# A change to a kernel

A Trainium2 kernel in raw Bass. Each change is traced through the code before it is run; then its result is given, and at the end why.

## The inputs

From the reference program:

~~~python
D_MODEL = 1024
BATCH = 1
SEQ = 256
DEPTH = 2
DEC_BATCH = 8
DEC_SEQ = 1
PAST_LEN = 2048
PAGE_SIZE = 128
N_AB_LAYERS = (DEPTH + 1) // 2
N_C_LAYERS = DEPTH // 2
CHUNK = 64
GLA_HEADS = 4
GLA_DK = D_MODEL // 2 // GLA_HEADS
GLA_DV = D_MODEL // GLA_HEADS
GLA_KEY = GLA_HEADS * GLA_DK
GLA_VAL = GLA_HEADS * GLA_DV
GLA_RANK = 16
GLA_NORMALIZER = 16.0
SSD_INNER = D_MODEL
SSD_HEADDIM = 64
SSD_HEADS = SSD_INNER // SSD_HEADDIM
SSD_STATE = 128
SSD_GROUPS = 2
SSD_CONV = 4
SSD_CONV_DIM = SSD_INNER + 2 * SSD_GROUPS * SSD_STATE
HG_EXPAND = 128
HG_HEADS = D_MODEL // HG_EXPAND
HG_F = HG_HEADS * HG_EXPAND
HG_I = D_MODEL
HG_DI = HG_I // HG_HEADS
N_EXPERTS = 16
N_GROUPS = 4
EXPERTS_PER_GROUP = N_EXPERTS // N_GROUPS
TOP_K = 2
D_FF_EXPERT = 512
ALPHA = (2 * DEPTH) ** 0.25
BETA = (8 * DEPTH) ** -0.25
EPS = 1e-5
AB_SPLITS = (GLA_KEY, GLA_KEY, GLA_VAL, GLA_VAL, GLA_RANK, SSD_INNER, SSD_CONV_DIM, SSD_HEADS)
AB_IN = sum(AB_SPLITS)
C_IN = sum(C_SPLITS)
~~~

The reference program's inputs, by name, type and shape:

~~~text
x_prompt: float32 [1, 256, 1024]
x_sample: float32 [8, 1, 1024]
state_gla: float32 [1, 8, 4, 128, 256]
state_ssd: float32 [1, 8, 16, 128, 64]
state_conv: float32 [1, 8, 3, 1536]
state_hgrn: float32 [1, 8, 8, 128, 128]
w_in_ab: float32 [1, 1024, 5664]
w_gk2: float32 [1, 16, 512]
b_gk2: float32 [1, 512]
gla_norm_w: float32 [1, 256]
conv_w: float32 [1, 4, 1536]
conv_b: float32 [1, 1536]
dt_bias: float32 [1, 16]
a_log: float32 [1, 16]
d_skip: float32 [1, 16]
ssd_norm_w: float32 [1, 1024]
w_out_ab: float32 [1, 2048, 1024]
w_in_c: float32 [1, 1024, 4096]
lower_bounds: float32 [2, 1024]
hg_norm_w: float32 [1, 128]
w_out_c: float32 [1, 1024, 1024]
router_w: float32 [1024, 16]
router_bias: float32 [16]
w_gate: float32 [2, 16, 1024, 512]
w_up: float32 [2, 16, 1024, 512]
w_down: float32 [2, 16, 512, 1024]
ln1_w: float32 [2, 1024]
ln1_b: float32 [2, 1024]
ln2_w: float32 [2, 1024]
ln2_b: float32 [2, 1024]
~~~

## The kernel

This version passes the check below. Parts that the changes do not touch are left out, as marked.

~~~python
import itertools
from contextlib import ExitStack
import concourse.bass as bass
from concourse import mybir
F32 = mybir.dt.float32
ALU = mybir.AluOpType
ACT = mybir.ActivationFunctionType
AX = mybir.AxisListType.X
P = 128
D = 1024
DC = D // P
NP = 256
# ... lines 13 to 21 left out
E_N, E_G, E_K, FF = 16, 4, 2, 512
# ... lines 23 to 26 left out
QUADS = E_N // E_G
ROWS = P // E_G
DCAP = NB // 2
PCAP = ROWS - DCAP
# ... lines 31 to 33 left out
BIG = 1.0e30
# ... lines 35 to 41 left out
C_POINTS = [12] + [(DC * 12 + sum(C_FEED) * h + at) // DC
                   for h in range(8) for at in (sum(C_FEED[:4]), sum(C_FEED[:7]), sum(C_FEED))]
ROUTER_W = 32
VEC_N = V_N + DC * ROUTER_W + E_N + 8
# ... lines 46 to 57 left out
AB_POINTS = [AB_GLA] + [(DC * AB_GLA + HEAD_POINTS[2] * h + at) // DC for h in range(4) for at in HEAD_POINTS]
# ... lines 59 to 69 left out
def trunk_program(nc, ins, outs):
# ... lines 71 to 78 left out
    with ExitStack() as ctx:
        def sb(name, shape, dt=F32):
            return ctx.enter_context(nc.sbuf_tensor(name, shape, dt))
        sems = {}
        def sem(name):
            if name not in sems:
                sems[name] = ctx.enter_context(nc.semaphore(name))
            return sems[name]
        bank = [ctx.enter_context(nc.psum_tensor(f"bank{i}", [P, 512], F32)) for i in range(8)]
        ring = sb("ring", [P, SLOTS, SLOT_W])
        xT = sb("xT", [P, DC, T])
        A = sb("A", [P, AB_CHUNKS, T])
        W = sb("W", [P, 10880])
        ident = sb("ident", [P, P])
        ones = sb("ones", [P, P])
        mean_ones = sb("mean_ones", [P, P])
        causal = sb("causal", [P, P])
        restart = sb("restart", [P, NP])
        vecs = sb("vecs", [P, VEC_N])
        cols = vecs[:, 0:V_N]
        router = vecs[:, V_N:V_N + DC * ROUTER_W].rearrange("p (c e) -> p c e", e=ROUTER_W)
        rbias = vecs[:, V_N + DC * ROUTER_W:V_N + DC * ROUTER_W + E_N]
        dskip = vecs[:, V_N + DC * ROUTER_W + E_N:VEC_N]
        small = sb("small", [16, 4])
        lbc = sb("lbc", [P, 3, 8])
        score = sb("score", [P, 3, E_N])
# ... lines 105 to 111 stand in the diff
        iota = sb("iota", [P, ROWS])
        over = sb("over", [P, 1], mybir.dt.int32)
        eps_col = sb("eps_col", [P, 1])
        spread = sb("spread", [P, 3072])
        XB = spread[:, :].rearrange("p (b n) -> p b n", n=512)
        def area(base, *shape):
            n = 1
            for s in shape:
                n *= s
            assert base + n <= W.shape[1]
            v = W[:, base:base + n]
            if len(shape) == 2:
                v = v.rearrange("p (a b) -> p a b", a=shape[0])
            if len(shape) == 3:
# ... lines 126 to 160 left out
        MOE_HALVES = 6 * E_N
# ... lines 162 to 176 left out
        def half_index(q, i, half, g):
            return QUAD_HALVES * q + 8 * i + 4 * half + g
        def expert_half(layer, q, i, half, g):
            return home_of(HOMES[layer][half_index(q, i, half, g)]).rearrange("p (c n) -> p c n", c=4)
        def expert_ready(eng, layer, q, i, half):
            n = halves_read(layer, q, i, half) - 1
            eng.wait_ge(sem(f"moe_filled{n % FILLS}"), 64 * (n // FILLS + 1))
        def halves_read(layer, q, i, half):
            return 6 * (QUADS * layer + q) + 2 * i + half + 1
# ... lines 186 to 195 left out
        class Steps:
            def __init__(self, eng, name):
                self.eng, self.sem, self.n = eng, sem(name), 0
            def add(self, ins):
                ins.then_inc(self.sem, 1)
                self.n += 1
            def settle(self):
                self.eng.wait_ge(self.sem, self.n)
            def run(self, ins):
                self.add(ins)
                self.settle()
# ... lines 207 to 217 left out
        BLOCK_PARTS = (slice(0, P), slice(P, T))
# ... lines 219 to 234 left out
        def gathered(eng, affine, i, n):
            eng.wait_ge(sem("gather_ready"), 4 * n + (i + 1))
            for c in (2 * i, 2 * i + 1):
                at = 8 * (n // QUADS) + c
                done = affine(xg[:, c, :, 0:PCAP],
                              gather_bank(i)[:, c % 2 * 8 * PCAP:(c % 2 + 1) * 8 * PCAP].rearrange("p (r s) -> p r s", r=8),
                              cols[:, V_LN1W + at:V_LN1W + at + 1], cols[:, V_LN1B + at:V_LN1B + at + 1])
# ... lines 242 to 247 left out
        def _(sp):
# ... lines 249 to 264 left out
            def fill(n, src):
# ... lines 266 to 272 left out
            def fill_first(src):
                for half in range(2):
                    part = slice(HALF_W * half, HALF_W * (half + 1))
                    sp.dma_start(place_of(AB_IN0)[:, part], src[:, part]).then_inc(
                        sem("slot_filled0" if half else "first_filled"), 16)
# ... lines 278 to 291 left out
            def fill_expert(layer, k):
                q, r = divmod(k, QUAD_HALVES)
                i, r = divmod(r, 8)
                half, g = divmod(r, 4)
# ... lines 296 to 302 left out
                n = halves_read(layer, q, i, half) - 1
                sp.dma_start(home_of(home), src[:, HALF_W * half:HALF_W * (half + 1)]).then_inc(
# ... lines 305 to 310 left out
            def fill_over(layer):
                sp.wait_ge(sem("over_known"), layer + 1)
                flag = sp.value_load(over[0:1, 0:1], min_val=0, max_val=1)
                with sp.If(flag > 0):
                    sp.wait_ge(sem("moe_read"), MOE_HALVES // 4 * (layer + 1))
                    with sp.Fori(0, E_N) as e:
                        sp.wait_ge(sem("over_read"), E_N * layer + e + 1)
                        for i, src in enumerate(expert_views(layer, bass.ds(e, 1))):
                            sp.dma_start(ring[:, i, :], src).then_inc(sem(f"over_filled{i}"), 16)
                    sp.wait_ge(sem("over_read"), E_N * (layer + 1) + 1)
                if layer == 0:
                    with sp.If(flag < 1):
                        for i in range(3):
                            sp.sem_inc(sem(f"over_filled{i}"), 16 * E_N)
# ... lines 325 to 327 left out
            for g in range(11):
                if g:
                    fill(AB_IN0 + g, w_ab[g])
                if g == 1:
                    for i in range(2):
                        fill(GLA_ST0 + i, st_gla[i])
                if g == 2:
                    for i in range(2):
                        fill(SSD_ST0 + i, st_ssd[i])
            for g in range(4):
                fill(AB_OUT0 + g, w_oab[g])
            fill_experts(0)
            fill_over(0)
            for g in range(4):
                if g == 1:
                    sp.wait_ge(sem("norm_roots"), 2)
                fill(c_in(g), w_c[g])
            for i in range(2):
                fill(HG_ST0 + i, st_hgrn[i])
            for g in range(4, 8):
                fill(c_in(g), w_c[g])
            for g in range(2):
                fill(C_OUT0 + g, w_oc[g])
# ... lines 351 to 361 left out
        gkg = sb("gkg", [P, 4, T])
        decx = sb("decx", [P, 8, NB])
        glan_half = sb("glan_half", [P, 2])
# ... lines 365 to 374 left out
        pairs = area(9408, 2, 192)
# ... lines 376 to 404 left out
        hms = sb("hms", [P, 2, 4])
        READ = area(9248, 256)
        def query_columns(h):
            at = 5632 + 256 * (h % 2)
            return W[:, at:at + 258].rearrange("p (i x) -> p i x", x=129)[:, :, 0:P:32]
        def padded_query(h, b):
            at = 5632 + 256 * (h % 2) + 32 * b
            return W[:, at:at + 32]
# ... lines 413 to 426 left out
        def v_spread(layer, h, b):
            if layer == 0:
                return spread[:, 256 * b:256 * (b + 1)]
            at = 1024 * (h % 2) + 128 * b
            return spread[:, at:at + 128]
# ... lines 432 to 463 left out
        s_steps = W[:, 10544:10672]
        s_egd = s_steps.rearrange("p (h b) -> p b h", h=SSD_HEADS)
        dtT_rows = sb("dtT", [P, 3, T])
        dtT = dtT_rows[0:16]
        @block.gpsimd
        def _(pool):
            st = Steps(pool, "pool_steps")
            st.add(pool.memset(ident[:, :], 0.0))
            st.add(pool.memset(ones[:, :], 1.0))
            st.add(pool.memset(mean_ones[:, :], 1.0 / D))
            st.add(pool.memset(causal[:, :], 1.0))
            st.add(pool.memset(strict[:, :], 1.0))
            st.add(pool.memset(eps_col[:, :], EPS))
# ... lines 477 to 483 stand in the diff
            st.settle()
            st.add(pool.tensor_copy(iota[:, 0:PCAP], over_iota[:, 0:PCAP].bitcast(mybir.dt.int32)))
            st.add(pool.memset(iota[:, PCAP:ROWS], -1.0))
            st.add(pool.affine_select(out=ident[:, :], in_=ident[:, :], compare_op=ALU.not_equal, fill=1.0, base=0,
                                      pattern=[[-1, P]], channel_multiplier=1))
            st.add(pool.affine_select(out=causal[:, :], in_=causal[:, :], compare_op=ALU.is_ge, fill=0.0, base=0,
                                      pattern=[[1, P]], channel_multiplier=-1))
            st.add(pool.affine_select(out=strict[:, :], in_=strict[:, :], compare_op=ALU.is_ge, fill=0.0, base=-1,
                                      pattern=[[1, P]], channel_multiplier=-1))
            st.add(pool.memset(restart[:, :].rearrange("p (c t) -> p c t", t=C)[:, :, 0:1], 0.0))
            for i in range(2):
# ... lines 495 to 502 stand in the diff
            st.add(pool.memset(W[:, 5632:6144], 0.0))
            st.add(pool.memset(dtT_rows[:, :, :], 0.0))
            st.settle()
            pool.sem_inc(sem("consts_made"), 1)
            def store_prompt_state(layer, h, dv, dst_p):
                pool.wait_ge(sem("heads_states_ready"), 4 * layer + h + 1)
                pool.dma_start(dst_p[0, 0, h], ST[:, h % 2, NC - 1, 0:dv]).then_inc(
                    sem(f"heads_prompt_state_stored{h % 2}"), 16)
            def prompt_states_stored(heads):
                for i in range(2):
                    pool.wait_ge(sem(f"heads_prompt_state_stored{i}"), 16 * heads // 2)
            def spread_v(layer, h, dv):
                n = 4 * layer + h
# ... lines 516 to 520 left out
                at = 1024 * v_home(layer, h)
                pool.dma_start(spread[:, at:at + NB * dv],
                               v_rows[layer][h:h + 1].rearrange("o b v -> o (b v)").to_broadcast([P, NB * dv])).then_inc(
                    sem(f"heads_dec_spread{v_home(layer, h)}"), 16)
            def gate_head_gla(h):
# ... lines 526 to 530 left out
                st.settle()
# ... lines 532 to 534 left out
                st.settle()
# ... lines 536 to 540 left out
                st.settle()
# ... lines 542 to 559 left out
            def decay_ssd(h):
                g, half = h // 2, h % 2
                if h == 0:
                    pool.wait_ge(sem("steps_spread"), 16)
                slot_ready(pool, SSD_ST0 + half)
                for b in range(HALF * half, HALF * (half + 1)):
                    s = ssd_state(g, b)
                    st.add(pool.tensor_tensor(s, s, s_egd[:, b, 8 * g:8 * g + 8].rearrange("p (h o) -> p h o", o=1)
                                              .to_broadcast([P, 8, 64]), ALU.mult))
                st.settle()
# ... lines 570 to 587 left out
            pool.dma_start(s_steps, step_rows.rearrange("o h a -> o (h a)").to_broadcast([P, NB * SSD_HEADS])
                           ).then_inc(sem("steps_spread"), 16)
            def spread_eg(g):
                for i in range(2):
                    pool.dma_start(s_eg[64 * i:64 * i + 64, :].rearrange("p (j t) -> p j t", t=CS),
                                   eg_rows.rearrange("(g j i) t -> g i j t", g=2, i=2)[g:g + 1, i].to_broadcast([64, 4, CS])
                                   ).then_inc(sem("eg_spread"), 16)
            def spread_g(g):
                pool.dma_start(W[:, 0:2048], g_rows[g:g + 1].rearrange("g c h t -> g (c h t)").to_broadcast([P, 2048])
                               ).then_inc(sem("g_spread"), 16)
            def spread_x(g):
# ... lines 599 to 603 left out
                for i, (dst, b0, b1) in enumerate(((XB, 0, 6), (XB_LATE, 6, NB))):
                    pool.dma_start(dst.rearrange("p b n -> p (b n)"),
                                   xd_rows[g:g + 1, b0:b1].rearrange("g b n -> g (b n)").to_broadcast([P, 512 * (b1 - b0)])
# ... lines 607 to 642 left out
            def expert_start(layer):
                pool.wait_ge(sem("decode_inputs"), 2 * layer + 1)
                for g in range(E_G):
                    st.add(pool.tensor_copy(xg[:, :, g:2 * E_G:E_G, PCAP:ROWS],
                                            normed_decode.rearrange("p c (b i) -> p c b i", b=2)))
                st.settle()
# ... lines 649 to 663 left out
            st.settle()
# ... lines 665 to 685 left out
        def _(pe):
            pe.sem_inc(sem("over_read"), 1)
            def wake_clock(count):
                pe.wait_ge(sem("pool_steps"), 2)
                for i in range(count):
                    pe.matmul(bank[0][:, 0:P], ones[:, :], ones[:, :], start=True, stop=True)
            def project_small():
                pe.wait_ge(sem("w_small_loaded"), 16)
                for half in range(2):
                    pe.wait_ge(sem(f"x_loaded{half}"), 16)
                    for c in range(4 * half, 4 * half + 4):
# ... lines 697 to 730 left out
            def gated_heads(layer, nh, dv, qa, ka, va, v_ready, between, fill, tail=lambda: None):
# ... lines 732 to 746 left out
                def scores(h):
# ... lines 748 to 751 left out
                    for c in range(NC):
                        s = slice(c * C, (c + 1) * C)
# ... lines 754 to 756 left out
                    for i in range(NC // 2):
                        s = slice(i * P, (i + 1) * P)
                        tr = pe.transpose(bank[3][:, s], hb["EL"][:, s], ident[:, :])
                    tr.then_inc(sem("heads_k_turned"), 1)
                def update(h):
                    hb = head_area(h)
                    pe.wait_ge(sem("heads_kv_copied"), 3 * (H0 + h) + 3)
                    for c in range(NC):
                        rows = slice(C * (c % 2), C * (c % 2) + C)
# ... lines 766 to 768 left out
                def outputs(h):
# ... lines 770 to 774 left out
                    for i in range(2):
# ... lines 776 to 787 left out
                        else:
                            fill(h, 8)
# ... lines 790 to 818 left out
                for h in range(nh):
                    fill(h, 0)
                    if h + 1 < nh:
                        turn_v(h + 1)
                    fill(h, 1)
                    fill(h, 2)
                    if h >= 1:
                        turn_out(h - 1)
                    fill(h, 3)
                    if h + 1 < nh:
                        scores(h + 1)
                    fill(h, 4)
                    fill(h, 5)
                    fill(h, 6)
                    fill(h, 7)
                    outputs(h)
                    fill(h, 9)
                    if h + 1 < nh:
                        update(h + 1)
                    fill(h, 10)
                    fill(h, 11)
                tail()
                turn_out(nh - 1)
            def decays_token_major():
                pe.wait_ge(sem("dt_steps"), 2)
                t = bank[6]
                for c in range(NCS):
                    s = slice(c * CS, (c + 1) * CS)
# ... lines 847 to 849 left out
                for c in range(NCS):
                    mm = pe.matmul(t[:, 80 + 16 * c:96 + 16 * c],
                                   dtT[:, 1, (c + 1) * CS - 1:(c + 1) * CS].to_broadcast([16, P]), ident[0:16, 0:16],
# ... lines 853 to 861 left out
            for g in range(2):
# ... lines 863 to 866 left out
                for c in range(NCS):
                    s = slice(c * CS, (c + 1) * CS)
# ... lines 869 to 872 left out
                for c in range(NCS):
                    s = slice(c * CS, (c + 1) * CS)
                    for j in range(4):
                        pe.transpose(bank[1 + c][:, j * P:(j + 1) * P], A[:, XS0 + 4 * g + j, s], ident[:, :])
                for c in range(NCS):
                    s = slice(c * CS, (c + 1) * CS)
                    mm = pe.matmul(bank[4][:, c * P:(c + 1) * P], BT[:, s], CT[:, s], start=True, stop=True)
                mm.then_inc(sem("ssd_turned"), 1)
                def square_sums(of):
                    pe.wait_ge(sem("ssd_squared"), of + 1)
                    for j in range(4):
                        mm = pe.matmul(bank[3][:, 0:T], ones[:, :], s_sq[:, j, :], start=(j == 0), stop=(j == 3))
# ... lines 885 to 964 left out
            def norm_squares(k):
                if k % 2 == 0:
                    for c in range(DC):
                        pe.wait_ge(sem("norm_squares"), SQUARES * (k // 2) + c + 1)
                        mm = pe.matmul(square_bank(k)[:, 0:T], ones[:, :], lnsq[:, c, :], start=(c == 0), stop=(c == DC - 1))
                else:
                    for b, part in enumerate(BLOCK_PARTS):
                        for j, (c0, c1) in enumerate(SCATTER):
                            pe.wait_ge(sem("norm_squares"), SQUARES * (k // 2) + DC + 3 * b + j + 1)
                            for c in range(c0, c1):
                                mm = pe.matmul(square_bank(k)[:, part], ones[:, :], lnsq[:, c, part],
                                               start=(c == 0), stop=(c == DC - 1))
                mm.then_inc(sem("norm_sum"), 1)
            def experts(layer):
# ... lines 979 to 994 left out
                pe.wait_ge(sem("moe_logits"), 3 * layer + 2)
                for b, n in enumerate((P, P, NB)):
                    pe.matmul(bank[2][0:n, 288 + 16 * b:304 + 16 * b], logits4[:, b * P:b * P + n], quarter[:, :],
                              start=True, stop=False)
                    mm = pe.matmul(bank[2][0:n, 288 + 16 * b:304 + 16 * b], ones[:, 0:n], folded_bias[:, 0:E_N],
                                   start=False, stop=True)
                mm.then_inc(sem("moe_logits"), 1)
                for i in range(1, 4):
                    turn_tokens(i)
                def keep_clock(count):
                    for i in range(count):
                        pe.matmul(bank[0][:, 0:P], ident[:, :], causal[:, :], start=True, stop=True)
                stage_wait(pe, 3 * layer + 3)
# ... lines 1008 to 1014 stand in the diff
                L0 = QUADS * layer
                def gather(q):
                    for i in range(4):
                        if q == 1 and i == 0:
                            pe.wait_ge(sem("moe_slots"), 2 * layer + 2)
                            pe.wait_ge(sem("pt_copied"), 3 * (layer + 1))
                        if q >= 2 and i == 2:
                            pe.wait_ge(sem("moe_added"), 12 * (L0 + q - 1))
                        for c in range(2):
                            for b in range(2):
                                at = (2 * c + b) * E_G * PCAP
                                mm = pe.matmul(gather_bank(i)[:, at:at + E_G * PCAP],
                                               xtm[:, b, (2 * i + c) * P:(2 * i + c + 1) * P],
                                               SEL[:, q, b, :, 0:PCAP], start=True, stop=True)
                        mm.then_inc(sem("gather_ready"), 1)
                def gate_up(q, i):
                    for half in range(2):
                        expert_ready(pe, layer, q, i, half)
                        w = [expert_half(layer, q, i, half, g) for g in range(E_G)]
                        for b in range(2):
                            out = up_bank(b) if i else gate_bank(b)
                            for c in range(4 * half, 4 * half + 4):
                                if i == 0 and b == 0 and c % 2 == 0:
                                    pe.wait_ge(sem(f"xg_copied{c // 2 % 2}"), 2 * (L0 + q) + c // 4 + 1)
                                for g in range(E_G):
                                    mm = pe.matmul(out[ROWS * g:ROWS * (g + 1), :], xg[:, c, E_G * b + g, :], w[g][:, c % 4, :],
                                                   start=(c == 0), stop=(c == DC - 1))
                            if b == 0 and half == 1:
                                mm.then_inc(sem("block_done"), 1)
                        mm.then_inc(sem("moe_read"), 1)
                def turn_hidden(q, b):
                    pe.wait_ge(sem("moe_hidden"), 2 * (L0 + q) + b + 1)
                    for f in range(4):
                        tr = pe.transpose(gate_bank(b)[:, f * P:(f + 1) * P], hid[:, b, f * P:(f + 1) * P], ident[:, :])
                    tr.then_inc(sem("moe_turned"), 1)
                def down(q, i):
                    expert_ready(pe, layer, q, 2, i)
                    w = [expert_half(layer, q, 2, i, g) for g in range(E_G)]
# ... lines 1053 to 1063 left out
                def y_ready(q, b, half):
                    if b == 0:
                        pe.wait_ge(sem("y_copied0"), 2 * (L0 + q) + half + 1)
                    elif q + 1 == QUADS and half == 1:
                        pe.wait_ge(sem("y_copied_late"), layer + 1)
                    else:
                        pe.wait_ge(sem("y_copied1"), (2 * QUADS - 1) * layer + 2 * q + half + 1)
# ... lines 1071 to 1091 left out
                pe.wait_ge(sem("moe_slots"), 2 * layer + 1)
# ... lines 1093 to 1095 left out
                for q in range(QUADS):
                    gate_up(q, 0)
                    if q == 0:
                        turn_weights()
                        flag = pe.value_load(over[0:1, 0:1], min_val=0, max_val=1)
# ... lines 1101 to 1112 left out
                return flag
            def over_experts(layer, flag):
                E0 = E_N * layer
                with pe.If(flag > 0):
# ... lines 1117 to 1119 left out
                    for b in range(2):
                        tr = pe.transpose(bank[7][0:16, b * P:(b + 1) * P], rt[:, 6, b, :], ident[:, :])
                    tr.then_inc(sem("over_gates"), 1)
                    with pe.Fori(0, E_N) as e:
# ... lines 1124 to 1133 left out
                                    mm = pe.matmul(bank[2 * i + f % 2][:, 0:NP], over_slot(i, 8)[:, c, f * P:(f + 1) * P],
                                                   xT[:, c, 0:NP], start=(c == 0), stop=(c == DC - 1))
                            mm.then_inc(sem("over_gu"), 1)
                        pe.wait_ge(sem("over_filled2"), 16 * x + 16)
                        pe.wait_ge(sem("over_hidden"), 4 * x + 6)
                        for d in range(DC):
                            pe.wait_ge(sem("over_added"), DC * x + d + 1)
                            for f in range(4):
                                mm = pe.matmul(bank[4 + d % 2][:, 0:NP], over_slot(2, 8)[:, 4 * (d // 4) + f, (d % 4) * P:(d % 4 + 1) * P],
                                               oh_[:, f, :], start=(f == 0), stop=(f == 3))
                            mm.then_inc(sem("over_down"), 1)
                        pe.wait_ge(sem("over_down"), DC * x + DC)
                        pe.sem_inc(sem("over_read"), 1)
                    pe.wait_ge(sem("over_added"), DC * E_N * (layer + 1) + 2)
# ... lines 1148 to 1167 stand in the diff
                out_part(m, gla_half + ssd_half)
            residual_sum(0)
            norm_squares(0)
            pe.sem_inc(sem("stage_ended"), 1)
            over_flag = experts(0)
            finish_experts(0, over_flag)
            pe.sem_inc(sem("stage_ended"), 1)
            def project_c(m):
                n, i = c_in(m // 4), m % 4
                slot_ready(pe, n)
                if m >= 2:
                    pe.wait_ge(sem("in1_copied"), m - 1)
                for c in range(DC):
# ... lines 1181 to 1212 left out
            norm_squares(2)
# ... lines 1214 to 1218 left out
        def _(act):
# ... lines 1220 to 1227 left out
            def exps(layer, h):
# ... lines 1229 to 1233 left out
                st.settle()
# ... lines 1235 to 1289 left out
            def gated_heads(layer, nh, dv, between, fill, late_fill):
# ... lines 1291 to 1346 left out
                for h in range(nh):
                    if h + 1 < nh:
                        copy_v(h + 1)
                    fill(h, 0)
# ... lines 1351 to 1354 left out
                    fill(h, 1)
# ... lines 1356 to 1372 left out
            def copy_decays():
# ... lines 1374 to 1378 left out
                st.settle()
# ... lines 1380 to 1387 left out
            st.settle()
            act.sem_inc(sem("w_steps"), 1)
            for g in range(2):
                act.wait_ge(sem("ssd_turned"), 2 * g + 2)
                st.add(act.copy(s_btm[:, :, :], bank[4][:, 256:512].rearrange("p (c k) -> p c k", k=P)))
                st.settle()
# ... lines 1394 to 1403 left out
                st.settle()
# ... lines 1405 to 1428 left out
            def norm_part(k, bcol, after):
                act.preload_act_table_set("natural_log_exp_and_others")
                if k % 2 == 0:
                    for c in range(DC):
                        act.wait_ge(sem("norm_centered"), DC * (k // 2) + c + 1)
                        act.activation(lnsq[:, c, :], xT[:, c, :], ACT.Square, scale=D ** -0.5).then_inc(sem("norm_squares"), 1)
                else:
                    for b, part in enumerate(BLOCK_PARTS):
                        for j, (c0, c1) in enumerate(SCATTER):
                            act.wait_ge(sem("moe_added"), 48 * (k // 2) + 36 + 2 * (3 * b + j + 1))
                            act.activation(lnsq[:, c0:c1, part], xacc[:, c0:c1, part], ACT.Square, scale=D ** -0.5).then_inc(
                                sem("norm_squares"), 1)
# ... lines 1441 to 1451 left out
            def experts(layer):
                E0 = E_N * layer
# ... lines 1454 to 1456 left out
                st.settle()
# ... lines 1458 to 1482 left out
                def turned(q, b):
                    act.wait_ge(sem("moe_turned"), 2 * (L0 + q) + b + 1)
                    act.copy(hT[:, b, :], gate_bank(b)[:, :]).then_inc(sem("hT_copied"), 1)
# ... lines 1486 to 1505 left out
                flag = act.value_load(over[0:1, 0:1], min_val=0, max_val=1)
                for q in range(QUADS):
                    silu(q, 0)
                    silu(q, 1)
                    turned(q, 0)
# ... lines 1511 to 1513 left out
                    turned(q, 1)
# ... lines 1515 to 1518 left out
                with act.If(flag > 0):
                    with act.Fori(0, E_N) as e:
# ... lines 1521 to 1529 left out
                if layer == 0:
                    with act.If(flag < 1):
                        act.sem_inc(sem("over_sel"), E_N)
                        act.sem_inc(sem("over_silu"), 4 * E_N)
# ... lines 1534 to 1568 left out
        def _(dve):
            st = Steps(dve, "dve_steps")
            def tt(out, a, b, op):
                st.run(dve.tensor_tensor(out, a, b, op))
            dve.wait_ge(sem("consts_made"), 1)
            dve.tensor_reduce(quarter[:, :], ident[:, :].rearrange("p (q e) -> p e q", q=4)[:, 0:E_N, :], AX, ALU.add
# ... lines 1575 to 1580 left out
            dve.tensor_tensor(lbc[:, 2, :], cols[:, V_LB + 8:V_LB + 16], cols[:, V_LB:V_LB + 8], ALU.subtract
# ... lines 1582 to 1586 left out
            st.settle()
# ... lines 1588 to 1597 left out
            for c in range(NCS):
                s = slice(c * CS, (c + 1) * CS)
                st.add(dve.tensor_tensor_scan(dtT[:, 1, s], ones[0:16, 0:CS], dtT[:, 2, s], 0.0, ALU.mult, ALU.add))
            st.add(dve.tensor_copy(dtT[:, 1, NP:T], dtT[:, 2, NP:T]))
            st.settle()
            dve.sem_inc(sem("dt_steps"), 1)
            def conv_steps(i):
# ... lines 1605 to 1610 left out
                for k in range(3):
# ... lines 1612 to 1619 left out
                    st.settle()
# ... lines 1621 to 1636 left out
            def gated_heads(layer, nh, dv, qa, ka, ga, oa, scale, q_ready, fill):
                H0, J = 4 * layer, dv // P
                v4 = lambda t: t.rearrange("p (c t) -> p c t", t=C)
                def prep(h):
# ... lines 1641 to 1643 left out
                    st.add(dve.tensor_tensor(v4(hb["E1"]), G4, G4[:, :, C // 2 - 1:C // 2].to_broadcast([P, NC, C]),
                                             ALU.subtract))
                    st.add(dve.tensor_tensor(v4(hb["EL"]), G4[:, :, C - 1:C].to_broadcast([P, NC, C]), G4, ALU.subtract))
                    st.settle()
                    dve.sem_inc(sem("heads_g_scanned"), 1)
                def prods(h):
# ... lines 1650 to 1657 left out
                    st.settle()
# ... lines 1659 to 1662 left out
                def mask(h):
# ... lines 1664 to 1666 left out
                    for k in range(2):
                        rows = slice(C * k, C * k + C)
                        st.add(dve.tensor_tensor(SC_BLOCKS[rows, NC // 2 * (h % 2):NC // 2 * (h % 2 + 1), rows],
                                                 score_bank(layer)[rows, 0:P].rearrange("p (i t) -> p i t", t=C),
                                                 causal[rows, rows].rearrange("p (o t) -> p o t", o=1)
                                                 .to_broadcast([C, NC // 2, C]), ALU.mult))
                    st.settle()
# ... lines 1674 to 1687 left out
                def decode(h, half):
                    if half == 0:
                        dve.wait_ge(sem("heads_decayed"), H0 + h + 1)
                        dve.wait_ge(sem(f"heads_dec_spread{v_home(layer, h)}"), 16 * v_loads(layer, h))
                    for b in range(4 * half, 4 * half + 4):
# ... lines 1693 to 1696 left out
                def sums(h):
                    n = H0 + h
                    for i, squares in enumerate((HSQ, READ)):
                        dve.wait_ge(sem("heads_squared"), 2 * n + i + 1)
                        red = dve.tensor_reduce(hms[:, h % 2, 2 * i:2 * i + 2 - i],
                                                squares[:, 0:(2 - i) * dv].rearrange("p (i v) -> p i v", v=dv), AX, ALU.add)
                        st.add(red)
                    st.settle()
                    dve.sem_inc(sem("heads_sums"), 1)
                def scaled(h):
# ... lines 1707 to 1711 left out
                    st.settle()
# ... lines 1713 to 1725 left out
                for h in range(nh):
# ... lines 1727 to 1731 left out
                    fill(h, "first")
                    if h >= 1:
                        place_reads(h - 1)
                    fill(h, "scores")
# ... lines 1736 to 1742 left out
                    fill(h, "late")
# ... lines 1744 to 1748 left out
                    sums(h)
# ... lines 1750 to 1752 left out
                    fill(h, "end")
# ... lines 1754 to 1759 left out
            st.run(dve.tensor_tensor(s_w[:, :, :], s_el[:, :, :], s_tm[:, 0:2, :], ALU.subtract))
# ... lines 1761 to 1763 left out
            for g in range(2):
                hs = slice(8 * g, 8 * g + 8)
                def per_head(a, n, w=64):
                    return a.rearrange("p (h o) -> p h o", o=1).to_broadcast([n, 8, w])
# ... lines 1768 to 1783 left out
                st.add(dve.tensor_tensor(s_g0[:, :, :], bank[4][:, 0:256].rearrange("p (c t) -> p c t", t=P),
                                         causal[:, :].rearrange("p (o t) -> p o t", o=1).to_broadcast([P, NCS, P]), ALU.mult))
                st.settle()
# ... lines 1787 to 1791 left out
                def distances(pr):
                    dve.wait_ge(sem("g_spread"), 16 * (g + 1))
                    for i in range(2):
                        for c in range(NCS):
                            hh = 2 * pr + i
                            st.add(dve.tensor_scalar(s_E[:, c, hh, :], s_E[:, c, hh, :],
                                                     s_tm[:, c, 8 * g + hh:8 * g + hh + 1], 0.0, ALU.subtract, ALU.min))
                    st.settle()
# ... lines 1800 to 1819 left out
                for c in range(NCS):
                    st.run(dve.tensor_tensor(s_E[:, c, :, :], s_E[:, c, :, :],
                                             s_g0[:, c, :].rearrange("p (o t) -> p o t", o=1).to_broadcast([P, 8, P]), ALU.mult))
# ... lines 1823 to 1848 left out
                st.settle()
# ... lines 1850 to 1876 left out
            def layer_norm(k, src):
                if k % 2 == 0:
                    dve.wait_ge(sem("norm_sum"), 2 * k + 1)
                    for c in range(DC):
                        dve.tensor_tensor(xT[:, c, :], src[:, c, :], mean_bank(k)[:, 0:T], ALU.subtract).then_inc(
                            sem("norm_centered"), 1)
                dve.wait_ge(sem("norm_roots"), k + 1)
            def fold_router(layer):
                at = 8 * layer
                st.run(dve.tensor_tensor(folded, router, cols[:, V_LN1B + at:V_LN1B + at + DC].rearrange(
                    "p (c o) -> p c o", o=1).to_broadcast([P, DC, ROUTER_W]), ALU.mult))
                st.run(dve.tensor_reduce(folded_bias, folded.rearrange("p c e -> p e c"), AX, ALU.add))
                st.run(dve.tensor_tensor(folded, router, cols[:, V_LN1W + at:V_LN1W + at + DC].rearrange(
                    "p (c o) -> p c o", o=1).to_broadcast([P, DC, ROUTER_W]), ALU.mult))
            def rooted_logits(layer):
# ... lines 1892 to 1896 left out
                at = 8 * layer
                def over_chunks(a):
                    return a.rearrange("p (o t) -> p o t", o=1).to_broadcast([P, DC, NB])
                def over_tokens(a):
                    return a.rearrange("p (c o) -> p c o", o=1).to_broadcast([P, DC, NB])
                st.run(dve.tensor_tensor(normed_decode, xT[:, :, NP:T], over_chunks(lnr[:, NP:T]), ALU.mult))
                st.run(dve.tensor_tensor(normed_decode, normed_decode, over_tokens(cols[:, V_LN1W + at:V_LN1W + at + DC]),
                                         ALU.mult))
                st.run(dve.tensor_tensor(normed_decode, normed_decode, over_tokens(cols[:, V_LN1B + at:V_LN1B + at + DC]),
# ... lines 1906 to 1916 left out
                                      ).then_inc(sem("norm_done_dve"), 1)
                scale(0)
                scale(1)
                scale(2)
                scale(3)
                scale(4)
                shift(3)
                scale(5)
                scale(6)
                shift(5)
                scale(7)
                shift(7)
                dve.wait_ge(sem("norm_done_dve"), 3 * (k + 1))
# ... lines 1930 to 1937 stand in the diff
                def each(t, n):
                    return t.rearrange("p n (e o) -> p n e o", o=1).to_broadcast([P, n, 4, 4])
                def other(t, n):
                    return t.rearrange("p n (o j) -> p n o j", o=1).to_broadcast([P, n, 4, 4])
                def turned(t):
                    return t.rearrange("p n e j -> p n j e")
                def table(t, n):
                    return t[:, :].rearrange("p (n e j) -> p n e j", n=1, e=4).to_broadcast([P, n, 4, 4])
# ... lines 1946 to 1999 stand in the diff
                    gathered(dve, affine, i, QUADS * layer)
                norm_scale(2 * layer, V_LN1W + 8 * layer, V_LN1B + 8 * layer)
                def over_gates():
                    st.run(dve.tensor_scalar(t1[:, 0:2, :], place, PCAP + 0.5, None, ALU.is_gt))
                    tt(rt[:, 6, 0:2, :], t1[:, 0:2, :], gate[:, 0:2, :], ALU.mult)
                def weigh_decode(b):
                    st.add(dve.tensor_tensor(
                        WS2_SLOTS[:, :, b, :, PCAP:ROWS],
                        ident[0:NB, DCAP * b:DCAP * (b + 1)].rearrange("p (q g i) -> p q g i", q=1, g=1).to_broadcast(
                            [NB, QUADS, E_G, DCAP]),
                        gate[0:NB, 2, :].rearrange("p (g q o) -> p q g o", q=QUADS, o=1).to_broadcast([NB, QUADS, E_G, DCAP]),
                        ALU.mult))
                st.add(dve.memset(WS2, 0.0))
                for q in range(QUADS):
                    st.add(dve.tensor_tensor(WS_SLOTS[:, q], SEL[:, q], over_rows(gate[:, :, :], q), ALU.mult))
                st.settle()
                for b in range(2):
                    weigh_decode(b)
                st.settle()
                dve.sem_inc(sem("moe_weighted"), 1)
                over_gates()
                st.settle()
            def experts(layer):
                E0 = E_N * layer
# ... lines 2024 to 2048 left out
                def minus_mean():
                    mean = mean_bank(2 * layer + 1)[:, 0:T]
                    return dve.tensor_tensor(xacc[:, :, :], xacc[:, :, :], mean.rearrange(
                        "p (o t) -> p o t", o=1).to_broadcast([P, DC, T]), ALU.subtract)
                def centred_copies():
                    q = QUADS - 1
                    for i in range(2):
                        dve.wait_ge(sem("block_done"), 4 * (L0 + q) + i + 3)
                        st.add(dve.tensor_reduce(row_means[:, 0, i:i + 1], down_bank(i, 0)[:, :], AX, ALU.add))
# ... lines 2058 to 2060 left out
                        st.add(dve.tensor_reduce(row_means[:, 1, i:i + 1], down_bank(i, 1)[:, :], AX, ALU.add))
# ... lines 2062 to 2064 left out
                def block_mean(b):
                    st.settle()
# ... lines 2067 to 2069 left out
                def add_back(q):
                    for b in range(2):
                        for j, (c0, c1) in enumerate(SCATTER):
# ... lines 2073 to 2077 left out
                            for part, of in ((slice(P * b, P * (b + 1)), slice(0, P)), (slice(NP, T), slice(P, SPREAD_N))):
                                dve.tensor_tensor(xacc[:, c0:c1, part], xacc[:, c0:c1, part], back[:, :, of], ALU.add).then_inc(
                                    sem("moe_added"), 1)
                flag = dve.value_load(over[0:1, 0:1], min_val=0, max_val=1)
# ... lines 2082 to 2093 left out
                with dve.If(flag > 0):
# ... lines 2095 to 2097 left out
                    with dve.Fori(0, E_N) as e:
                        x = E0 + e
                        dve.tensor_copy(osel, ident[0:16, bass.ds(e, 1)].to_broadcast([16, P])).then_inc(sem("over_sel"), 1)
# ... lines 2101 to 2113 left out
                    dve.wait_ge(sem("over_added"), DC * E_N * (layer + 1) + 2)
                    dve.wait_ge(sem("over_resummed"), 2 * layer + 1)
                    minus_mean().then_inc(sem("over_resummed"), 1)
                if layer == 0:
                    with dve.If(flag < 1):
                        for name, k in (("gates", 2), ("sel", E_N), ("weighted", 4 * E_N),
                                        ("hidden", 4 * E_N), ("added", DC * E_N)):
# ... lines 2121 to 2157 left out
def kernel(**inputs):
# ... lines 2159 to 2178 left out
    laid = {
# ... lines 2180 to 2185 left out
        "vectors": np.concatenate(
            [columns(v[n]) for n in ("b_gk2", "gla_norm_w", "ssd_norm_w", "ln1_w", "ln1_b", "ln2_w", "ln2_b", "hg_norm_w",
                                     "lower_bounds")]
            + [np.pad(v["router_w"].reshape(DC, P, E_N), ((0, 0), (0, 0), (0, ROUTER_W - E_N))).transpose(1, 0, 2).reshape(P, -1),
               np.broadcast_to(v["router_bias"], (P, E_N)),
# ... lines 2191 to 2216 left out
~~~

## The check

Each version is built for the chip and then run in the instruction-level simulator with its race detector on. The run must end, and the outputs must be finite and agree with the reference within bounds. A version can fail by a data race, a semaphore race, a deadlock, NaN or inf, wrong values, a read of memory that it has not written, or a refusal by the build. The simulator fills memory that was never written with NaN and refuses most reads of bytes that still belong to an earlier tile. The race detector takes semaphore waits and drains, with what follows from them, as order. Queue order serves between TensorE's matmuls and transposes, except in the row-tile case below; on another engine it does not order a compute instruction's write after an earlier compute instruction's read, whatever the distance. It also counts as data races, when nothing orders them, two engines on one PSUM bank and 32-partition quadrant, reads included; two matmuls from different row tiles of one tiling mode into one bank and quadrant; and two Pool instructions in which different Q7 cores both read or both write the same 16 partitions, the cores being counted from each operand's start partition. A wait on an engine's compute instruction covers its earlier compute instructions. Most reads of SBUF or PSUM bytes last written under another tensor's name are refused, padding included.

## Change 1, to the kernel above

~~~diff
--- before.py
+++ after.py
@@ -105,7 +105,6 @@
         gate = sb("gate", [P, 3, E_N])
         rt = sb("rt", [P, 8, 3, E_N])
         later = sb("later", [P, 16])
-        itself = sb("itself", [P, 16])
         wins = sb("wins", [P, 8])
         quarter = sb("quarter", [P, E_N])
         strict = sb("strict", [P, P])
@@ -477,7 +476,6 @@
             st.add(pool.memset(score[:, :, :], 0.5))
             st.add(pool.memset(restart[:, :], 1.0))
             st.add(pool.memset(later[:, :], 1.0))
-            st.add(pool.memset(itself[:, :], 0.0))
             for i in range(2):
                 st.add(pool.iota(rt[:, 0, i, 0:4].bitcast(mybir.dt.int32), pattern=[[-1, 4]], base=2 + i, channel_multiplier=0))
             st.add(pool.iota(over_iota.bitcast(mybir.dt.int32), pattern=[[1, 64]], base=1, channel_multiplier=0))
@@ -495,8 +493,6 @@
                 st.add(pool.tensor_copy(wins[:, 4 * i:4 * i + 4], rt[:, 0, i, 0:4].bitcast(mybir.dt.int32)))
             four = lambda t: t[:, :].rearrange("p (a b) -> p a b", a=4)
             st.add(pool.affine_select(out=four(later), in_=four(later), compare_op=ALU.is_ge, fill=0.0, base=-1,
-                                      pattern=[[-1, 4], [1, 4]], channel_multiplier=0))
-            st.add(pool.affine_select(out=four(itself), in_=four(itself), compare_op=ALU.not_equal, fill=-BIG, base=0,
                                       pattern=[[-1, 4], [1, 4]], channel_multiplier=0))
             st.settle()
             st.add(pool.memset(SC_BLOCKS, 0.0))
@@ -1008,7 +1004,8 @@
                 keep_clock(10)
                 pe.wait_ge(sem("moe_chosen"), layer + 1)
                 chosen = rt[:, 3, :, :]
-                pe.matmul(bank[3][:, 0:2 * E_N], strict[:, :], chosen[:, 0:2, :], start=True, stop=True)
+                pe.matmul(bank[3][:, 0:2 * E_N], strict[:, :], chosen[:, 0:2, :], start=True, stop=True).then_inc(
+                    sem("moe_places"), 1)
                 pe.matmul(bank[3][:, 2 * E_N:4 * E_N], ones[:, :], chosen[:, 0:2, :], start=True, stop=True).then_inc(
                     sem("moe_places"), 1)
                 keep_clock(4)
@@ -1148,20 +1145,17 @@
                     for c in range(DC):
                         mm = norm_sum(2 * layer + 1, xacc, c)
                     mm.then_inc(sem("over_resummed"), 1)
-                    if layer == 0:
-                        norm_squares(1)
+                    norm_squares(2 * layer + 1)
             def settle_over():
                 for name, k in (("gates", 1), ("sel", E_N), ("gu", 4 * E_N), ("down", DC * E_N), ("read", E_N),
                                 ("resummed", 2)):
                     pe.sem_inc(sem("over_" + name), k)
             def finish_experts(layer, flag):
-                if layer == 0:
-                    with pe.If(flag < 1):
-                        norm_squares(1)
+                with pe.If(flag < 1):
+                    norm_squares(2 * layer + 1)
+                    if layer == 0:
                         settle_over()
                 over_experts(layer, flag)
-                if layer == 1:
-                    norm_squares(3)
             for m in range(4):
                 out_part(m, ssd_half)
             for m in range(4, DC):
@@ -1930,8 +1924,9 @@
             def affine(out, x, w, b):
                 return dve.tensor_scalar(out, x, w, b, ALU.mult, ALU.add)
             def route(layer):
+                st.add(dve.memset(pairs[:, 1, :].rearrange("p (n x) -> p n x", x=16)[:, :, 0:16:5], 0.0))
                 dve.wait_ge(sem("moe_scores"), layer + 1)
-                sel, t1, top, oh = (rt[:, i, :, :] for i in range(4))
+                sel, t1, oh = rt[:, 0, :, :], rt[:, 2, :, :], rt[:, 3, :, :]
                 mx = rt[:, 4, :, 0:1]
                 grp = rt[:, 5, :, 0:4]
                 tt(sel, score[:, :, :], rbias[:, :].rearrange("p (o e) -> p o e", o=1).to_broadcast([P, 3, E_N]), ALU.add)
@@ -1946,54 +1941,57 @@
                 def wins_of(k, n):
                     return wins[:, 4 * k:4 * k + 4].rearrange("p (n e) -> p n e", n=1).to_broadcast([P, n, 4])
                 v = rt[:, 0, :, :].rearrange("p b (g i) -> p (b g) i", i=4)
-                w = rt[:, 1, :, :].rearrange("p b (g i) -> p (b g) i", i=4)
-                top2 = rt[:, 2, :, :].rearrange("p b (g i) -> p (b g) i", i=4)
-                both, beats = (pairs[:, i, :].rearrange("p (n e j) -> p n e j", e=4, j=4) for i in range(2))
+                sums = pairs[:, 0, 0:72].rearrange("p (n x) -> p n x", x=6)
+                beats = pairs[:, 1, :].rearrange("p (n e j) -> p n e j", e=4, j=4)
+                beats_at = pairs[:, 1, :].rearrange("p (n x) -> p n x", x=16)
                 gbeats, gdiff = (rt[:, i, :, :].rearrange("p b (e j) -> p b e j", j=4) for i in (7, 3))
-                gw, gsel = rt[:, 5, :, 4:8], rt[:, 6, :, 0:4]
-                st.add(dve.tensor_tensor(both, each(v, 12), other(v, 12), ALU.add))
-                st.add(dve.tensor_tensor(beats, each(v, 12), other(v, 12), ALU.is_ge))
-                st.settle()
-                st.add(dve.tensor_tensor(both, both, table(itself, 12), ALU.add))
-                st.add(dve.tensor_tensor(beats, beats, table(later, 12), ALU.mult))
-                st.settle()
-                st.run(dve.tensor_reduce(grp, pairs[:, 0, :].rearrange("p (b g x) -> p b g x", b=3, g=4), AX, ALU.max))
-                st.add(dve.tensor_tensor(both, beats, turned(beats), ALU.subtract))
+                gw = rt[:, 5, :, 4:8]
+                gsel = pairs[:, 0, 96:108]
+                chosen_by, chosen = (rt[:, i, :, :].rearrange("p b (g i) -> p (b g) i", i=4) for i in (1, 3))
+                at = 0
+                for gap in (1, 2, 3):
+                    n = 4 - gap
+                    st.add(dve.tensor_tensor(sums[:, :, at:at + n], v[:, :, 0:n], v[:, :, gap:4], ALU.add))
+                    at += n
+                for gap in (1, 2, 3):
+                    n = 4 - gap
+                    above, below = slice(gap, gap + 5 * (n - 1) + 1, 5), slice(4 * gap, 16, 5)
+                    st.add(dve.tensor_tensor(beats_at[:, :, above], v[:, :, 0:n], v[:, :, gap:4], ALU.is_ge))
+                    st.add(dve.tensor_tensor(beats_at[:, :, below], v[:, :, gap:4], v[:, :, 0:n], ALU.is_gt))
+                dve.wait_ge(st.sem, st.n - 6)
+                st.run(dve.tensor_reduce(grp, pairs[:, 0, 0:72].rearrange(
+                    "p (b g x) -> p b g x", b=3, g=4), AX, ALU.max))
                 st.add(dve.tensor_tensor(gbeats, each(grp, 3), other(grp, 3), ALU.is_ge))
-                st.settle()
-                st.add(dve.tensor_reduce(w, both, AX, ALU.add))
-                st.add(dve.tensor_tensor(gbeats, gbeats, table(later, 3), ALU.mult))
-                st.settle()
-                st.add(dve.tensor_tensor(top2, w, wins_of(0, 12), ALU.is_ge))
-                st.add(dve.tensor_tensor(gdiff, gbeats, turned(gbeats), ALU.subtract))
-                st.settle()
+                st.add(dve.tensor_reduce(chosen_by, beats, AX, ALU.add))
+                dve.wait_ge(st.sem, st.n - 1)
+                st.run(dve.tensor_tensor(gbeats, gbeats, table(later, 3), ALU.mult))
+                st.run(dve.tensor_tensor(gdiff, gbeats, turned(gbeats), ALU.subtract))
                 st.run(dve.tensor_reduce(gw, gdiff, AX, ALU.add))
-                st.run(dve.tensor_tensor(gsel, gw, wins_of(1, 3), ALU.is_ge))
-                st.run(dve.tensor_tensor(oh.rearrange("p b (g i) -> p b g i", i=4), top.rearrange("p b (g i) -> p b g i", i=4),
-                                         gsel.rearrange("p b (g o) -> p b g o", o=1).to_broadcast([P, 3, 4, 4]), ALU.mult))
-                dve.sem_inc(sem("moe_chosen"), 1)
+                st.run(dve.tensor_tensor(gsel.rearrange("p (b g) -> p b g", b=3), gw, wins_of(1, 3), ALU.is_ge))
+                dve.scalar_tensor_tensor(chosen, chosen_by, 1.5, gsel.rearrange("p (n o) -> p n o", o=1).to_broadcast([P, 12, 4]),
+                                         ALU.is_ge, ALU.mult).then_inc(sem("moe_chosen"), 1)
+                dve.wait_ge(sem("moe_chosen"), layer + 1)
                 tt(gate[:, :, :], score[:, :, :], oh, ALU.mult)
-                st.run(dve.tensor_reduce(mx, gate[:, :, :], AX, ALU.add))
-                st.run(dve.reciprocal(mx, mx))
-                tt(gate[:, :, :], gate[:, :, :], mx.to_broadcast([P, 3, E_N]), ALU.mult)
-                dve.wait_ge(sem("moe_places"), layer + 1)
                 place = rt[:, 7, 0:2, :]
                 psum = bank[3][:, 0:2 * E_N].rearrange("p (b e) -> p b e", e=E_N)
+                dve.wait_ge(sem("moe_places"), 2 * layer + 1)
                 st.run(dve.scalar_tensor_tensor(place, psum, 1.0, oh[:, 0:2, :], ALU.add, ALU.mult))
                 def over_rows(a, q):
                     return a[:, 0:2, q:E_N:E_G].rearrange("p b (g o) -> p b g o", o=1).to_broadcast([P, 2, E_G, ROWS])
                 def one_hot(q):
-                    st.add(dve.tensor_tensor(
+                    return dve.tensor_tensor(
                         SEL[:, q], iota[:, :].rearrange("p (b g s) -> p b g s", b=1, g=1).to_broadcast([P, 2, E_G, ROWS]),
-                        over_rows(rt[:, 7, :, :], q), ALU.is_equal))
-                one_hot(0)
-                st.add(dve.tensor_reduce(mx[:, 0, :], bank[3][:, 2 * E_N:4 * E_N], AX, ALU.max))
-                st.settle()
-                dve.sem_inc(sem("moe_slots"), 1)
+                        over_rows(rt[:, 7, :, :], q), ALU.is_equal)
+                one_hot(0).then_inc(sem("moe_slots"), 1)
+                st.run(dve.tensor_reduce(mx, gate[:, :, :], AX, ALU.add))
+                st.run(dve.reciprocal(mx, mx))
+                tt(gate[:, :, :], gate[:, :, :], mx.to_broadcast([P, 3, E_N]), ALU.mult)
                 for q in range(1, QUADS):
-                    one_hot(q)
-                st.add(dve.tensor_scalar(over[:, :], mx[:, 0, :], PCAP + 0.5, None, ALU.is_gt))
-                st.settle()
+                    st.add(one_hot(q))
+                dve.wait_ge(sem("moe_places"), 2 * layer + 2)
+                st.run(dve.tensor_reduce(mx[:, 0, :], bank[3][:, 2 * E_N:4 * E_N], AX, ALU.max))
+                st.run(dve.tensor_scalar(over[:, :], mx[:, 0, :], PCAP + 0.5, None, ALU.is_gt))
+                dve.wait_ge(sem("moe_slots"), 2 * layer + 1)
                 dve.sem_inc(sem("moe_slots"), 1)
                 dve.sem_inc(sem("over_known"), 1)
                 for i in (1, 3):
~~~

### Trace

1. Hunks in order.
 - The `itself` tensor goes, with its memset and affine_select on Pool.
 - In PE `experts`, the first places matmul into `bank[3][:, 0:32]` gains its own `moe_places` increment. The second, into `bank[3][:, 32:64]`, keeps its one.
 - In `over_experts` and `finish_experts`, `norm_squares(2*layer+1)` now sits inside the two `If` arms for both layers.
 - `route` starts with a strided memset of `pairs[:, 1]` before the `moe_scores` wait, and the name `top` goes.
 - The pair comparison is rewritten over `sums`, `beats_at`, `chosen_by` and `gsel`, and `moe_chosen` now rides on a compute instruction.
 - `place` waits for `moe_places` at `2*layer+1`, the gate sum and reciprocal move later, and `over` waits for `2*layer+2`. `moe_slots` rides on `one_hot(0)`.

2. Removed names. `itself` had three uses in the old text: the memset, the affine_select and `table(itself, 12)`. All three go. `top` was read by the old `oh` product, which is replaced. `t1` is still bound and `over_gates` uses it. `later` and `wins` are still built, since `four(later)` remains. Pool's `st` counts itself, so two fewer adds shift its waits consistently. PE's `pe.wait_ge(sem("pool_steps"), 2)` is met by the first two memsets, which are unchanged.

3. Diagonal memset. `[:, :, 0:16:5]` gives x = 0, 5, 10, 15, the four e = j entries, for 12 groups. These bytes are W columns 9600 to 9791. `READ` covers 9248 to 9503, so it meets `pairs[:, 0]` but not this half. Is some earlier user of 9600 to 9791 still active when the memset issues ahead of the `moe_scores` wait? The lines that could place another tensor there are partly left out, so this stays unjudged. Within `route` the memset is an `st.add`, and the next `tt` is an `st.run`, which waits for it.

4. Indices of the comparisons. For gap 1, n = 3: above = slice(1, 12, 5) = 1, 6, 11, which are (0,1), (1,2), (2,3). Below = slice(4, 16, 5) = 4, 9, 14. For gap 2, n = 2: above = slice(2, 8, 5) = 2, 7; below = slice(8, 16, 5) = 8, 13. For gap 3, n = 1: above = slice(3, 4, 5) = 3; below = 12. Every off-diagonal entry is written once and operand counts agree. Above uses `is_ge`, below uses `is_gt`, so each pair has exactly one winner. The sums take 3 + 2 + 1 = 6 columns, times 12 groups = 72, and `gsel` at 96 to 107 lies clear of them.

5. Values. Formerly w was wins minus e, compared with 2 - e from the iota of base 2. Now `chosen_by` is the full win count, compared with 1.5. Wins of 2 or 3 are kept, so the top two agree, ties included. The group test keeps base 3, meaning the single best group. The maximum of six pair sums equals the old maximum with the diagonal pushed to -BIG. Selection is unchanged.

6. Waits inside the DVE chain. After three sums and six comparisons, `dve.wait_ge(st.sem, st.n - 6)` covers the three sums. The `grp` run then waits for everything, comparisons included. `gbeats` and `chosen_by` are added, and n - 1 covers `gbeats`, which the next instruction rewrites. The following runs cover `chosen_by` before `scalar_tensor_tensor` reads it. `gdiff` shares rt[3] with `chosen`, and the `gw` run has finished reading it. The product increments `moe_chosen` and the DVE waits `layer + 1` before reading `oh`. All ordered.

7. The places matmuls. PE does, with no wait between: a matmul to `bank[3][:, 0:2 * E_N]` with an increment, then one to `bank[3][:, 2 * E_N:4 * E_N]` with an increment. In layer 0 `moe_places` goes 0, 1, 2. DVE does `dve.wait_ge(sem("moe_places"), 2 * layer + 1)`, so 1, and then `place` reads `psum = bank[3][:, 0:2 * E_N]` on all 128 partitions. Before the change the one increment was on the second matmul, so the old wait covered both.
 Is the second matmul ordered with that read in any other way? It waits for nothing the DVE does after `moe_chosen`, which the DVE issued earlier. The DVE's wait of 2 comes only later, before the `tensor_reduce` of columns 32 to 63. So the second PE write and the DVE read are unordered.

8. Do disjoint columns excuse it? One bank holds 512 fp32 columns, so 0 to 31 and 32 to 63 are both in bank 3, and both accesses cover all four quadrants. The Trainium skill's PSUM page says two engines on one bank and quadrant collide even at disjoint columns, and asks for guarding by bank × quadrant. The check states the same as a data race. The overlap does not depend on data: it is present in layer 0 and again in layer 1, where the wait is 3 of 4.

9. Remaining places. `moe_slots`: `one_hot(0)` raises it to 1, DVE waits for 1 and later `sem_inc` makes 2. PE waits 1 and 2, so each level has one source. `over` follows the wait of 2, then two runs, before `over_known`. `mx` is used for gates first, and the run of `tt` finishes reading it before the maximum overwrites `mx[:, 0]`.

10. PE branches. With the flag 0, `norm_squares(1)` and `settle_over` run for layer 0, and `norm_squares(3)` alone for layer 1. With the flag 1, `over_experts` runs `norm_squares(2 * layer + 1)` after the resum. Each arm executes it once, so `norm_sum` still rises once per call. No cycle shows.

11. Weighing. Selection values and DVE self-waits hold, and the branch move keeps counts. The early diagonal memset cannot be settled from the printed lines. The decisive fault is bank 3: the DVE `place` read is released by the first matmul while PE's second write to the same bank and quadrants is unordered with it. It is met in layer 0's routing, whatever the schedule of the rest. The forecast is a data race report, a PSUM bank conflict.

Verdict before the run: it fails with a data race (chance of passing: 5 in 100).

### Result

The version failed with a data race.

~~~text
PsumBankConflict: PSUM bank conflict (core 0): DVE READ(bank3) and the earlier PE WRITE(bank3) both use PSUM bank 3, partitions 0-31, and nothing orders them: the earlier instruction is PE instruction #826 and engine DVE is only synchronized with PE instructions through #825.
Prior Instruction I-2113 :  PE Matmult out=[dt.float32@bank3_set+32:[[512, 128], [1, 32]]] in=[dt.float32@rt_set+144:[[384, 128], [1, 32]], dt.float32@ones_set:[[128, 128], [1, 128]]] start_tensor_calc=True stop_tensor_calc=True tile_size=(128, 128) tile_position=(0, 0)  update:S[moe_places]++1
Current Instruction I-7593 : DVE TensorScalarPtr wait:S[moe_places]>=1 out=[dt.float32@rt_set+336:[[384, 128], [1, 32]]] in=[dt.float32@bank3_set:[[512, 128], [1, 32]], 1, dt.float32@rt_set+144:[[384, 128], [1, 32]]] op0=AluOpType.add reverse0=False op1=AluOpType.mult reverse1=False apply_transpose=False is_tensor_scalar_addr=False is_scalar_tensor_tensor=True is_tensor_tensor_scan=False negate_second_output=False  update:S[dve_steps]++1
~~~

## Trying a fix

Step 7 found this fault. PE #826, I-2113, is the ones matmul into columns 32 to 63 of bank 3. DVE I-7593 is the place read, released at moe_places 1 by PE #825, the strict matmul. The release must follow both writes. Likewise one_hot(0) must not release PE before the totals are read from bank 3.

~~~diff
--- before.py
+++ after.py
@@ -1005,6 +1005,5 @@
                 pe.wait_ge(sem("moe_chosen"), layer + 1)
                 chosen = rt[:, 3, :, :]
-                pe.matmul(bank[3][:, 0:2 * E_N], strict[:, :], chosen[:, 0:2, :], start=True, stop=True).then_inc(
-                    sem("moe_places"), 1)
+                pe.matmul(bank[3][:, 0:2 * E_N], strict[:, :], chosen[:, 0:2, :], start=True, stop=True)
                 pe.matmul(bank[3][:, 2 * E_N:4 * E_N], ones[:, :], chosen[:, 0:2, :], start=True, stop=True).then_inc(
                     sem("moe_places"), 1)
@@ -1975,6 +1974,7 @@
                 place = rt[:, 7, 0:2, :]
                 psum = bank[3][:, 0:2 * E_N].rearrange("p (b e) -> p b e", e=E_N)
-                dve.wait_ge(sem("moe_places"), 2 * layer + 1)
-                st.run(dve.scalar_tensor_tensor(place, psum, 1.0, oh[:, 0:2, :], ALU.add, ALU.mult))
+                dve.wait_ge(sem("moe_places"), layer + 1)
+                st.add(dve.scalar_tensor_tensor(place, psum, 1.0, oh[:, 0:2, :], ALU.add, ALU.mult))
+                st.run(dve.tensor_reduce(mx[:, 0, :], bank[3][:, 2 * E_N:4 * E_N], AX, ALU.max))
                 def over_rows(a, q):
                     return a[:, 0:2, q:E_N:E_G].rearrange("p b (g o) -> p b g o", o=1).to_broadcast([P, 2, E_G, ROWS])
@@ -1984,4 +1984,5 @@
                         over_rows(rt[:, 7, :, :], q), ALU.is_equal)
                 one_hot(0).then_inc(sem("moe_slots"), 1)
+                st.run(dve.tensor_scalar(over[:, :], mx[:, 0, :], PCAP + 0.5, None, ALU.is_gt))
                 st.run(dve.tensor_reduce(mx, gate[:, :, :], AX, ALU.add))
                 st.run(dve.reciprocal(mx, mx))
@@ -1989,7 +1990,5 @@
                 for q in range(1, QUADS):
                     st.add(one_hot(q))
-                dve.wait_ge(sem("moe_places"), 2 * layer + 2)
-                st.run(dve.tensor_reduce(mx[:, 0, :], bank[3][:, 2 * E_N:4 * E_N], AX, ALU.max))
-                st.run(dve.tensor_scalar(over[:, :], mx[:, 0, :], PCAP + 0.5, None, ALU.is_gt))
+                st.settle()
                 dve.wait_ge(sem("moe_slots"), 2 * layer + 1)
                 dve.sem_inc(sem("moe_slots"), 1)
~~~

One increment per layer now follows both matmuls, and both DVE reads of bank 3 finish before one_hot(0) raises moe_slots. The flag is computed before mx is reused, and a settle covers the later one-hot writes. The gate normalisation stays behind the first release. The remaining risks are the early diagonal memset of pairs and left-out users of bank 3 or mx, which the first fault could have hidden. Chance of passing: 80 in 100.

The patched version passed the check.

The run confirms that one increment after both matmuls orders the `place` read; the patched version was not run on a chip. This cures the reported fault but gives up the early start of `place`. Moving the totals read ahead of `one_hot(0)` adds order that no run tested alone. The cause's "must not release PE" there guesses at left-out lines: no printed line shows PE writing bank 3 between that release and the read. No other printed place needs mending.

## Why change 1 failed

The rule comes from the check and the PSUM page: two engines on one bank and 32-partition quadrant collide, disjoint columns included. In the starting kernel the only `moe_places` increment stood on the second matmul, so the wait covered both writes. A chip would be harmed if the two overlap in time: the page reports `PSUM_COLLISION` and wrong data for colliding reads.

The trace in hindsight. The forecast before the first run was right, and steps 7 and 8 decided it. Step 3 left the early diagonal memset unjudged because of left-out lines. The patched version keeps that memset and passed, so the doubt closes for the check. The layer 1 race in step 8, "3 of 4", follows from the code but was not run, as the first conflict ended the run.

To carry over. When a completion increment is added to an earlier matmul so that another engine can start sooner, check whether a later matmul still writes the same PSUM bank and quadrants, even in other columns, while neither the new wait covers it nor a wait orders it after the other engine's access.
